# A change to a kernel

A Trainium2 kernel in Tile. Each change is traced through the code before it is run; then its result is given, and at the end why.

## The inputs

From the reference program:

~~~python
D_MODEL = 1024
BATCH = 1
SEQ = 1024
DEPTH = 1
DEC_BATCH = 1
DEC_SEQ = 64
PAST_LEN = 1024
CHUNK = 64
EPS = 1e-6
NEG_INF = -1e30
RET_HEADS = 4
RET_DK = 256
RET_DV = D_MODEL // RET_HEADS
ROPE_BASE = 10000.0
SWA_HEADS = 16
SWA_KV_HEADS = 2
SWA_GROUP = SWA_HEADS // SWA_KV_HEADS
SWA_HD = 64
WINDOW = 128
WIN_CHUNKS = WINDOW // CHUNK
REL_BUCKETS = 32
REL_MAX_DIST = 128
N_MEM = 256
MEM_HEADS = 4
MEM_HD = D_MODEL // MEM_HEADS
D_FF = -(-(8 * D_MODEL) // (3 * 256)) * 256
SPLIT_SIZES = (RET_HEADS * RET_DK, RET_HEADS * RET_DK, RET_HEADS * RET_DV, RET_HEADS * RET_DV,
               SWA_HEADS * SWA_HD, SWA_KV_HEADS * SWA_HD, SWA_KV_HEADS * SWA_HD, D_MODEL, D_MODEL)
SPLIT_OFFS = tuple(int(o) for o in np.cumsum(SPLIT_SIZES)[:-1])
D_IN = sum(SPLIT_SIZES)
kernel_name = 'hybrid_retention_swa_stream_step'
~~~

The reference program's inputs, by name, type and shape:

~~~text
x_prompt: float32 [1, 1024, 1024]
x_sample: float32 [1, 64, 1024]
cache_ret_state: float32 [1, 1, 4, 256, 256]
cache_swa_k: float32 [1, 1, 128, 2, 64]
cache_swa_v: float32 [1, 1, 128, 2, 64]
cache_mem_k: float32 [1, 1, 256, 4, 256]
cache_mem_v: float32 [1, 1, 256, 4, 256]
mem_prompt: float32 [1, 256, 1024]
rel_bias: float32 [32, 16]
g_attn: float32 [1, 1024]
w_in: float32 [1, 1024, 7424]
w_ret_out: float32 [1, 1024, 1024]
w_swa_out: float32 [1, 1024, 1024]
w_mix_out: float32 [1, 1024, 1024]
swa_sinks: float32 [1, 16]
g_cross: float32 [1, 1024]
g_mem: float32 [1, 1024]
w_cq: float32 [1, 1024, 1024]
w_mk: float32 [1, 1024, 1024]
w_mv: float32 [1, 1024, 1024]
w_co: float32 [1, 1024, 1024]
g_ffn: float32 [1, 1024]
w_gate: float32 [1, 1024, 2816]
w_up: float32 [1, 1024, 2816]
w_down: float32 [1, 2816, 1024]
g_final: float32 [1024]
~~~

## The kernel

This version passes the check below. Parts that the changes do not touch are left out, as marked.

~~~python
import math
from contextlib import ExitStack, contextmanager, nullcontext
import numpy as np
import concourse.bacc as bacc
import concourse.bass as bass
import concourse.tile as tile
from concourse import mybir
from concourse.bass_utils import run_bass_kernel_spmd
F32 = mybir.dt.float32
F32R = mybir.dt.float32r
AF = mybir.ActivationFunctionType
ALU = mybir.AluOpType
# ... lines 13 to 15 left out
P = 128
D = 1024
KT = D // P
SEQ = 1024
SMP = 64
T = SEQ + SMP
# ... lines 22 to 24 left out
NBLK = SEQ // BLK
# ... lines 26 to 31 left out
NPAIR = 8
NKEY = 192
KC = SEQ + P + SMP
# ... lines 35 to 37 left out
def shape_constants():
# ... lines 39 to 48 left out
    dmask = np.zeros((H, P, BLK + P + SMP), f32)
# ... lines 50 to 52 left out
    for h in range(H):
# ... lines 54 to 57 left out
        dmask[h, :SMP, BLK + P:] = m[:SMP, :SMP]
# ... lines 59 to 86 left out
    def tile(self, name, dt=F32R, slot=None):
        if slot is None:
            slot, self.next = self.next, (self.next + 1) % KT
        return self.pool.tile([P, 2, T], dt, tag=f"slot{slot}", name=name)
class Kernel:
    def __init__(self, nc, tc, io, decay):
        self.nc, self.tc, self.io, self.decay = nc, tc, io, decay
# ... lines 94 to 96 left out
    def load(self, out, in_):
        return self.nc.sync.dma_start(out, in_).ins
    def store(self, out, in_):
        return self.store_by.dma_start(out, in_).ins
    def split(self, src, hi, lo):
        self.last_cast = self.nc.scalar.copy(hi, src).ins
        return self.nc.vector.tensor_tensor(out=lo, in0=src, in1=hi.bitcast(F32), op=ALU.subtract).ins
    def unit(self, src, blocks, width=P, room=None):
        return self.unit_parts(self.unit_raw(src, blocks, width, room), blocks, width)
    def unit_raw(self, src, blocks, width=P, room=None):
        raw = room() if room else self.wp.tile([P, 1024], F32, tag="raw", bufs=2, name="raw")
        self.loaded = self.load(raw[:, :blocks * width].rearrange("p (a b) -> p a b", b=width), src)
        return raw
    def unit_parts(self, raw, blocks, width=P):
        parts, per = [], 512 // width
        for a in range(0, blocks, per):
            w = min(per, blocks - a) * width
            q = self.new_op()
            self.split(raw[:, a * width:a * width + w], q[:, 0, :w], q[:, 1, :w])
# ... lines 116 to 125 left out
    def mm3(self, ps, wh, wl, xh, xl, start, stop):
        mm = self.nc.tensor.matmul
        mm(ps, wh, xh, start=start, stop=False)
        mm(ps, wh, xl, start=False, stop=False)
        self.last_mm = mm(ps, wl, xh, start=False, stop=stop).ins
    def dense(self, unit, xs, c0, n):
        ps = self.dense_psum()
        nk = len(xs)
        for k in range(nk):
            self.mm3(ps[:, :n], *unit[k], xs[k][:, 0, c0:c0 + n], xs[k][:, 1, c0:c0 + n], k == 0, k == nk - 1)
# ... lines 136 to 141 left out
    def weight_ops(self, raws, n=512, skip=()):
# ... lines 143 to 147 left out
        def put(name, src):
# ... lines 149 to 151 left out
            self.lows[name] = self.split(src, q[:, 0, :n], q[:, 1, :n])
# ... lines 153 to 177 left out
    def multiply(self, ps, w, xs, first=True, last=True):
        mm = self.nc.tensor.matmul
        for k, x in enumerate(xs):
            ks = slice(k * P, (k + 1) * P)
            start, stop = first and k == 0, last and k == len(xs) - 1
            for c in range(2):
                cs = slice(c * HC, (c + 1) * HC)
                mm(ps[:, c, :HC], w[:, 0, ks], x[:, 0, cs], start=start, stop=False)
                mm(ps[:, c, :HC], w[:, 0, ks], x[:, 1, cs], start=False, stop=False)
            for c in range(2):
                self.last_mm = mm(ps[:, c, :HC], w[:, 1, ks], x[:, 0, c * HC:(c + 1) * HC], start=False, stop=stop).ins
# ... lines 189 to 194 left out
    def plain_weights(self, raws, n=512):
        w = {}
        for j in range(2):
            for i in range(2):
                q = w[i, j] = self.new_op()
                self.split(raws[i][:, j * n:(j + 1) * n], q[:, 0, :n], q[:, 1, :n])
        return w
    def plain(self, w, x, emit, early=None, second=None):
        ps = {}
        def part(i, t, j):
            if j == 0:
                ps[i, t] = self.bank_pair()
            return self.multiply(ps[i, t], w[i, j], x[f"B{j + 1}{t + 1}"], j == 0, j == 1)
        for i, t in ((0, 0), (1, 0), (0, 1)):
            part(i, t, 0)
        if early is not None:
            with self.tc.issue_after(self.last_mm):
# ... lines 212 to 214 left out
        for i, t in emits:
            out.append(part(i, t, 1))
            if second is not None and len(out) == 1:
                second(emit(i, t, out[0], None))
        with self.tc.issue_after(self.last_mm):
# ... lines 220 to 222 left out
        part(1, 1, 0)
        emit(1, 1, part(1, 1, 1), None)
    def strassen(self, w, x, emit, part=False, before=None):
# ... lines 226 to 231 left out
        if before is not None:
            ps = self.product(w, x, "P2", "B21")
            self.added = add(u2, self.product(w, x, "P6", "T2"), u1).ins
            before()
            emit(0, 0, ps, u1)
        else:
            if part:
# ... lines 239 to 242 left out
        self.added = add(u5, self.product(w, x, "P5", "T1"), u2).ins
# ... lines 244 to 247 left out
        emit(1, 0, None if part else self.product(w, x, "P4", "T4"), u3)
    def gained(self, dst, c0, n, src, g, k):
        nc = self.nc
        hi, lo = dst[:, 0, c0:c0 + n], dst[:, 1, c0:c0 + n]
        nc.scalar.mul(hi, src, g[:, k:k + 1])
        nc.vector.scalar_tensor_tensor(lo, src, g[:, k:k + 1], hi.bitcast(F32), ALU.mult, ALU.subtract)
    def add_square(self, acc, src, first, pool, n):
        nc = self.nc
        if first:
            nc.scalar.activation(acc, src, AF.Square)
        else:
            sq = pool.tile([P, 384], F32, tag="sq", bufs=1, name="sq")
            nc.scalar.activation(sq[:, :n], src, AF.Square)
# ... lines 261 to 264 left out
    def rsqrt_steps(self, out, ps, count, root, times):
# ... lines 266 to 277 left out
        if times is not None:
            self.last_step = nc.vector.tensor_tensor(out=out, in0=out, in1=times, op=ALU.mult).ins
# ... lines 280 to 303 left out
    def spread_both(self, outs, rs):
        pb = self.bank_pair()
        for i, (out, r) in enumerate(zip(outs, rs)):
            for j, (a, w) in enumerate(self.spans(out.shape[1])):
                self.last_mm = self.nc.tensor.matmul(pb[:, i, a:a + w], r[:, j:j + 1].broadcast_to([P, P]), self.ident,
                                                     start=True, stop=True).ins
        for i, out in enumerate(outs):
            self.spreaded = self.nc.scalar.copy(out, pb[:, i, :out.shape[1]]).ins
    def run(self):
        nc, tc, io = self.nc, self.tc, self.io
        with ExitStack() as ctx:
            cp = ctx.enter_context(tc.tile_pool(name="const", bufs=1, reuse_waits="tile"))
            self.np = ctx.enter_context(tc.tile_pool(name="norm", bufs=1, reuse_waits="tile"))
            dp = ctx.enter_context(tc.tile_pool(name="scratch", bufs=1, reuse_waits="tile", space=DRAM))
# ... lines 318 to 330 left out
            self.sinks = cp.tile([P, NPAIR], F32, name="sinks")
# ... lines 332 to 341 left out
            self.d_skv = dp.tile([2, P, T], F32, name="d_skv")
            self.d_sq = dp.tile([NPAIR // 2, P, 17, 2, 64], F32, name="d_sq")
            with ExitStack() as sctx:
                self.rings = [Ring(sctx.enter_context(tc.tile_pool(name=f"ring{i}", bufs=1, reuse_waits="tile", side="right")))
# ... lines 346 to 375 left out
    def busy(self, count):
        ps = self.bank_pair()[:, 0, :P]
        for i in range(count):
            self.last_mm = self.nc.tensor.matmul(ps, self.ones, self.ones, start=True, stop=True).ins
    def start_phase(self, ctx):
        nc, tc, io = self.nc, self.tc, self.io
        g = self.gains[:, 0, :]
        xg = self.ring_tiles(0, KT // 2, "xg", F32)
# ... lines 384 to 412 left out
    def token_squares(self):
        nc, tags = self.nc, ("kt", "vb", "st", "ks", "qs")
        for i in range(9):
            w = P if i < 8 else SMP
# ... lines 417 to 419 left out
    def token_roots(self):
        for r in (self.rtok[:, :8], self.rtok[:SMP, 8:]):
            self.rsqrt(r, r, D)
    def spread_roots(self):
        for c0, n in ((0, 512), (512, 512), (1024, SMP)):
# ... lines 425 to 430 left out
    def memory_phase(self, mp):
        nc, tc, io = self.nc, self.tc, self.io
# ... lines 433 to 452 left out
        for m in range(KT):
# ... lines 454 to 456 left out
            self.store(self.d_mk[m // 2, :, m % 2, :], o)
            self.store(io["o_mk"][m], o)
            yield
        for h in range(H):
# ... lines 461 to 465 left out
            for t in range(2):
# ... lines 467 to 472 left out
                self.store(self.d_mv[h, :, t, :], o)
                self.store(io["o_mv"][t * P:(t + 1) * P, h * 256:(h + 1) * 256], o)
            yield
    def bias_table(self):
        nc, io = self.nc, self.io
# ... lines 478 to 485 left out
        self.store(self.d_rb.rearrange("h (r i c) -> (h r) i c", r=8, i=4),
                   rb.rearrange("p a b -> p (a b)").unsqueeze(1).broadcast_to([P, 4, 512]))
        row = self.np.tile([P, 16], F32, tag="row", bufs=1, name="row")[:1]
        self.load(row, io["sinks"])
        ps = self.norm_psum("ps")
        nc.tensor.matmul(ps[:, :16], self.ones[:1, :], row, start=True, stop=True)
        for e in range(2):
            rows = slice(e * 64, (e + 1) * 64)
            nc.vector.tensor_copy(self.sinks[rows, :], ps[rows, :16].rearrange("p (a b) -> p a b", b=2)[:, :, e])
        self.minus = self.np.tile([P, 16], F32, tag="row", bufs=1, name="minus")[:, :NPAIR]
        nc.vector.tensor_scalar(self.minus, self.sinks, -1.0, None, ALU.mult)
    def project_phase(self):
        nc, tc, io = self.nc, self.tc, self.io
        with ExitStack() as ctx:
# ... lines 500 to 510 left out
            flat = lambda o: o.rearrange("p b c -> p (b c)")
# ... lines 512 to 514 left out
            def taken(ps, sb):
                o = staged()
                if sb is None:
                    self.last_copy = nc.scalar.copy(o, ps).ins
                else:
                    nc.vector.tensor_tensor(out=o, in0=ps, in1=sb, op=ALU.add)
                return flat(o)
# ... lines 522 to 535 left out
            def rotated(w, h, j, before=None):
                done = {}
                def emit(i, t, ps, sb):
# ... lines 539 to 543 left out
                    sa, sb = flat(staged()), flat(staged())
# ... lines 545 to 551 left out
                    self.store(self.d_qkv[j, 2 * h, :, half(t)], a)
                    self.store(self.d_qkv[j, 2 * h + 1, :, half(t)], b)
                self.strassen(w, self.ops, emit, before=before)
            def values(w, h, by=self.strassen):
                def emit(i, t, ps, sb):
                    self.stores.append(self.load(self.d_qkv[2, 2 * h + i, :, half(t)], taken(ps, sb)))
                by(w, self.ops, emit)
            pair = lambda w, h: self.load_ops([io[w][2 * h + i] for i in range(2)])
            def queries(p):
                def put(i, t, o):
                    d = self.d_sq[p, :, :, i, :]
                    r = lambda x: x.rearrange("p (c q) -> p c q", q=64)
                    if t == 0:
                        self.store(d[:, 0:8, :], r(o[:, :512]))
                        self.store(d[:, 8, 0:32], o[:, 512:])
                    else:
                        self.store(d[:, 8, 32:64], o[:, :32])
                        self.store(d[:, 9:17, :], r(o[:, 32:]))
# ... lines 570 to 575 left out
            with tc.issue_after(self.x_loaded):
                raws = self.load_raws([io["w_k"][i] for i in range(2)])
            with tc.issue_after(self.cast), tc.issue_after(self.low), tc.issue_after(self.copied):
# ... lines 579 to 581 left out
            def last_operand():
# ... lines 583 to 585 left out
            with ExitStack() as rctx:
# ... lines 587 to 590 left out
                for h in range(H):
                    if h:
                        rotated(pair("w_k", h), h, 1)
                    else:
                        rotated(first, h, 1, last_operand)
                        added = self.added
                    if h == 0:
                        with tc.issue_after(added):
# ... lines 599 to 610 left out
                    if h == 1:
                        self.later.append(self.bias_table)
                project(self.load_ops((io["w_sk"], io["w_sv"])), lambda i, t, o: self.store(self.d_skv[i, :, half(t)], o))
# ... lines 614 to 616 left out
            for idx, w, act in ((1, "w_ga", AF.Sigmoid), (0, "w_rg", AF.Silu), (2, "w_gb", AF.Sigmoid)):
                for m in range(0, KT, 2):
# ... lines 619 to 627 left out
                    store = nc.gpsimd.dma_start if (idx, m) == (2, KT - 2) else nc.scalar.dma_start if idx else self.store
                    put = lambda i, t, o, idx=idx, m=m, store=store: store(self.d_gate[idx][m + i, :, half(t)], o)
                    other = None if idx else lambda i, m=m: self.d_ret[m + i]
                    with tc.issue_after(project(pair(w, m // 2), put, act, other)):
                        for i in range(steps.pop(0)):
                            if (idx, m, i) == (0, 6, 0):
                                with tc.issue_after(self.last_mm):
# ... lines 635 to 660 left out
    def retention(self, h):
        nc, io = self.nc, self.io
        mm = nc.tensor.matmul
        ra = self.ra
        dm = ra.tile([P, BLK + P + SMP], F32, tag="dm", bufs=1, name="dm")
        self.load(dm, io["c_dmask"][h])
        g256, g64 = float(self.decay[h][0]), float(self.decay[h][1])
        src = lambda j, c0, n: self.d_qkv[j, 2 * h:2 * h + 2, :, c0:c0 + n].rearrange("t p c -> p t c")
# ... lines 669 to 674 left out
        for b in range(NBLK):
            c0 = b * BLK
            ks, qs, vf = pair("ks"), aside("qs"), new("vf")
            kraw, qraw = ks[:, 1].bitcast(F32), qs[:, 1].bitcast(F32)
            self.load(kraw, src(1, c0, BLK))
            self.load(vf, src(2, c0, BLK))
            self.load(qraw, src(0, c0, BLK))
# ... lines 682 to 688 left out
            self.split(kraw, ks[:, 0], ks[:, 1])
            self.split(qraw, qs[:, 0], qs[:, 1])
# ... lines 691 to 697 left out
            pss = self.bank("pss")
            for jt in range(2):
                js = slice(jt * P, (jt + 1) * P)
                for dt in range(2):
                    self.mm3(pss[:, jt, :], ks[:, 0, dt, js], ks[:, 1, dt, js], qs[:, 0, dt, :], qs[:, 1, dt, :],
# ... lines 703 to 706 left out
            for jt, first, a, n in ((0, 0, 0, BLK), (1, P, BLK, BLK - P)):
                nc.vector.scalar_tensor_tensor(sf[:, a:a + n], pss[:, jt, first:], self.rtok[:, 2 * b + jt:2 * b + jt + 1],
                                               dm[:, a:a + n], ALU.mult, ALU.mult)
            self.split(sf, ss[:, 0], ss[:, 1])
# ... lines 711 to 732 left out
            if b < NBLK - 1:
                st = pair("st")
                self.split(state, st[:, 0], st[:, 1])
            self.ret_out(h, po, 2 * b, c0, BLK)
        self.store(io["o_rsp"][h].rearrange("(t p) e -> p t e", p=P), state)
        s0, vf = new("state"), new("vf")
        small = ra.tile([P, 5, SMP], F32, tag="sf", bufs=1, name="small")
        kf, qf, sf = small[:, :2], small[:, 2:4], small[:, 4]
        self.load(s0, io["cstate"][h].rearrange("(t p) e -> p t e", p=P))
        vf = vf[:, :, :SMP]
        for j, x in ((1, kf), (2, vf), (0, qf)):
            self.load(x, src(j, SEQ, SMP))
        kv = ra.tile([P, 2, BLK], F32, tag="kt", bufs=1, name="kvs")
        pk = self.turned(kf, SMP)
        nc.vector.tensor_scalar(kv[:SMP, 0, :], pk[:SMP, 0, :], self.tok[:SMP, 0, h, 8:], None, ALU.mult)
        pv = self.turned(vf, SMP)
        nc.vector.tensor_scalar(kv[:SMP, 1, :], pv[:SMP, 0, :], self.rtok[:SMP, 8:], None, ALU.mult)
        pss = self.bank("psss")
        for dt in range(2):
            self.last_mm = mm(pss[:SMP, 0, :SMP], kf[:, dt, :], qf[:, dt, :], start=dt == 0, stop=dt == 1).ins
        self.run_later()
        nc.vector.scalar_tensor_tensor(sf[:SMP], pss[:SMP, 0, :SMP], self.rtok[:SMP, 8:], dm[:SMP, BLK + P:],
                                       ALU.mult, ALU.mult)
        po = self.bank("pos")
        for dt in range(2):
            mm(po[:SMP, 0, :], qf[:, dt, :], s0[:, dt, :], start=dt == 0, stop=False)
        mm(po[:SMP, 0, :], sf[:SMP], kv[:SMP, 1, :], start=False, stop=True)
        pkv = self.bank("pkvs")
        for dt in range(2):
            mm(pkv[:, dt, :], kv[:SMP, 0, dt * P:(dt + 1) * P], kv[:SMP, 1, :], start=True, stop=True)
        nc.vector.scalar_tensor_tensor(s0, s0, g64, pkv, ALU.mult, ALU.add)
        self.store(io["o_rss"][h].rearrange("(t p) e -> p t e", p=P), s0)
        self.ret_out(h, po, 8, SEQ, SMP)
    def ret_out(self, h, po, t0, c0, n):
# ... lines 767 to 772 left out
            nc.scalar.activation(o[:w, i, :], po[:w, i, :], AF.Square, accum_out=v[:, i:i + 1])
        nc.scalar.copy(o[:w, :nt], po[:w, :nt])
        ts = slice(t0, t0 + nt)
        nc.vector.tensor_tensor(out=v, in0=v, in1=self.tok[:w, 2, h, ts], op=ALU.mult)
        self.rsqrt(r, v, 1, times=self.tok[:w, 1, h, ts])
        for i in range(nt):
            nc.scalar.mul(o[:w, i, :], o[:w, i, :], r[:, i:i + 1])
        def turn():
            with self.tc.issue_after(self.last_mm):
                pb = self.bank("pb")
                for i in range(nt):
                    for et in range(2):
                        nc.tensor.transpose(pb[:, et, i * P:i * P + w], o[:w, i, et * P:(et + 1) * P], self.ident[:w, :w])
                turned = ra.tile([P, 2, BLK], F32, tag="ot", bufs=1, name="ret_t")
                nc.vector.tensor_copy(turned[:, :, :n], pb[:, :, :n])
                self.store(self.d_ret[2 * h:2 * h + 2, :, c0:c0 + n].rearrange("t p c -> p t c"), turned[:, :, :n])
        self.later.append(turn)
    def load_raws(self, srcs):
        raws = []
        for src in srcs:
            raw = self.wp.tile([P, 1024], F32, tag="raw", bufs=2, name="raw")
            self.load(raw.rearrange("p (k m) -> p k m", m=P), src)
            raws.append(raw)
        return raws
    def load_ops(self, srcs):
        return self.weight_ops(self.load_raws(srcs))
    def stage_tiles(self):
        return [t[:, i, j * HALF:(j + 1) * HALF].rearrange("p (b c) -> p b c", b=2)
                for t in self.ring_tiles(0, 2, "stage", F32) for i in range(2) for j in range(2)]
    def swa_phase(self):
        with ExitStack() as ctx:
            filler = []
            def fill():
                pieces = self.filler()
                yield [pieces] * 2
                yield [pieces] * 4
                count, steps, done = 48 - 10, 2 * 17, 0
                for i in range(steps):
                    goal = count * (i + 1) // steps
                    yield [pieces] * (goal - done)
                    done = goal
                yield [pieces] * 8
            self.store_by = self.nc.gpsimd
            self.swa(ctx, fill())
            self.store_by = self.nc.sync
    def in_order(self, emit):
        with self.tc.issue_after(self.last_mm):
            return emit()
    def pieces(self, unit, xs, c0, n):
        ps = self.dense_psum()
        nk = len(xs)
        for k in range(nk):
            x = xs[k][:, :, c0:c0 + n]
            self.mm3(ps[:, :n], *unit[k], x[:, 0], x[:, 1], k == 0, k == nk - 1)
            if k == nk // 2 - 1:
                yield
        yield ps[:, :n]
    def swa(self, ctx, fill):
        nc, tc, io = self.nc, self.tc, self.io
        if True:
            sw = self.sw = ctx.enter_context(tc.tile_pool(name="sw", bufs=5, reuse_waits="tile"))
# ... lines 834 to 846 stand in the diff
                    n = min(P, KC - lo)
                    pt = self.dense_psum()
                    self.last_mm = nc.tensor.transpose(pt[:n, :P], vT[:, lo:lo + n], self.ident).ins
                    vt = vtok[lo] = vts.pop(0)
                    nc.scalar.copy(vt[:n, :], pt[:n, :P])
                return vtok[lo]
            rows = [slice(v * 64, v * 64 + 64) for v in range(2)]
            units = [(v, i) for v in range(2) for i in range(2)]
            halves = [(c, hf) for c in range(17) for hf in range(2)]
            live, outs = {}, {}
            def keys(c):
                kc = SEQ + P + SMP - NKEY if c == 16 else (c - 2) * 64
                j0 = 0 if c == 16 or c >= 2 else (2 - c) * 64
# ... lines 860 to 873 stand in the diff
                ps = pss[:, :, :2 * NKEY].rearrange("p v (i n) -> p v i n", n=NKEY)
                bs = bias.rearrange("p (v h i) n -> p v h i n", v=2, h=2)
                nm = sw.tile([P, 2, 2], F32, tag="nm", name="nm")
                for v, i in units:
                    u = quad(self.minus)[:, v, i:i + 1]
                    nc.vector.tensor_tensor_reduce(t[:, v, i, :nk], ps[:, v, i, :nk], bs[:, v, hf, i, j0:], -0.125, u,
                                                   ALU.add, ALU.min, nm[:, v, i:i + 1])
                den = sw.tile([P, 2, 2], F32, tag="den", name="den")
                es = sw.tile([P, 2, 2], F32, tag="es", name="es")
                ready = nc.vector.tensor_tensor(out=es, in0=snk, in1=nm, op=ALU.add).ins
                for v, i in units:
                    nc.scalar.activation(t[:, v, i, :nk], t[:, v, i, :nk], AF.Exp, bias=nm[:, v, i:i + 1], scale=-1.0,
                                         accum_out=den[:, v, i:i + 1])
                self.marks.append((ready, nc.scalar.activation(es, es, AF.Exp).ins))
                nc.vector.tensor_tensor(out=den, in0=den, in1=es, op=ALU.add)
                nc.vector.reciprocal(den, den)
                p, n, e = t.rearrange("p v i n -> p (v i) n")[:, :, :min(nk, P)], min(nk, P), None
                nc.gpsimd.tensor_tensor(out=p, in0=p, op=ALU.mult,
                                        in1=den.rearrange("p v i -> p (v i)").unsqueeze(2).broadcast_to([P, 4, n]))
                if nk == NKEY:
                    e = sw.tile([P, 2, 2, 64], F32, tag="e", bufs=4, name="e")
                    for v in range(2):
# ... lines 896 to 901 stand in the diff
                    live[c] = [values(ks + k0) for k0 in ((0, 64, P) if nk == NKEY else (0,))]
                (t, e), vt = live.pop((c, hf)), live[c]
                n = min(P, nk)
                pp = pw.tile([P, 512], F32, tag="pt0", name="pp")
                for j, (v, i) in enumerate(units):
                    self.last_mm = nc.tensor.transpose(pp[:n, j * P:(j + 1) * P], t[:, v, i, :n], self.ident).ins
                if hf == 0:
                    live[c, "T"] = [self.pw2.tile([P, 2, 512], F32, tag="pT0", name="pT"), self.pw2.tile([P, 512], F32, tag="pT1", name="pT")]
                pT = live[c, "T"][0][:n]
                nc.scalar.copy(pT[:, :, hf * 256:(hf + 1) * 256], pp[:n, :].rearrange("p (v i) -> p v i", v=2))
                cs = [slice(h * 256, (h + 1) * 256) for h in range(2)]
                parts = [[(h, v, vt[0][:n], pT[:, v, cs[h]]) for h in range(2) for v in range(2)]]
                if nk == NKEY:
                    pp = pw.tile([P, 512], F32, tag="pt1", name="pp")
                    for i in range(2):
                        x = e[:, i].rearrange("p r k -> p (r k)")
                        self.last_mm = nc.tensor.transpose(pp[:, i * P:(i + 1) * P], x, self.ident).ins
                    pT = live[c, "T"][1]
                    nc.vector.tensor_copy(pT[:, hf * 256:(hf + 1) * 256], pp[:, :256])
                    parts.append([(h, r ^ h, vt[2 - r][rows[r]], pT[rows[r], cs[h]]) for h in range(2) for r in (h, 1 - h)])
                live[c, "parts"] = parts
            def weigh(c, hf):
                if hf == 0:
                    return
                parts = live.pop((c, "parts"))
                po = pout.tile([P, 2, 512], F32, tag="out", name="pout")
                for j, part in enumerate(parts):
                    for h, v, val, pT in part:
                        self.last_mm = mm(po[rows[v], h, :256], val[:, rows[v]], pT, start=j == 0, stop=j == len(parts) - 1).ins
                if c % 2 == 0:
                    outs["osb"] = sw.tile([P, KT, 2, 64], F32, tag="osb", bufs=2, name="osb")
                osb = outs["osb"]
                nc.vector.tensor_copy(osb[:, :, c % 2, :].rearrange("p (h m) q -> p h m q", h=2),
                                      po[:, :, :256].rearrange("p h (m q) -> p h m q", q=64))
                if c % 2 == 1 or c == 16:
                    n = 128 if c % 2 == 1 else 64
                    c0 = (c // 2) * P
                    for m in range(0, KT, 4):
                        self.store(self.d_swa[m:m + 4, :, c0:c0 + n].rearrange("m p c -> p m c"),
                                   osb[:, m:m + 4].rearrange("p m a q -> p m (a q)")[:, :, :n])
            n = len(halves)
            for i in range(-2, n):
                if i > 0:
                    self.in_order(lambda: weigh(*halves[i - 1]))
                if i + 2 < n:
                    self.in_order(lambda: scores(*halves[i + 2]))
                if i >= 0:
                    self.in_order(lambda: turn(*halves[i]))
                for pieces in next(fill):
                    self.in_order(lambda: next(pieces, None))
# ... lines 952 to 960 stand in the diff
            self.in_order(lambda: weigh(*halves[n - 1]))
# ... lines 962 to 975 stand in the diff
                self.loaded = self.load(self.bias[e * 64:(e + 1) * 64], src)
# ... lines 977 to 982 stand in the diff
        self.load(dst[:, SEQ + P:], self.d_skv[i, :, SEQ:])
    def ld(self):
        self.lds.append(self.lds.pop(0))
        return self.lds[-1]
    def first_loads(self):
        nc, (c0, n) = self.nc, CH[0]
        after, self.first = self.loaded, []
        raw = self.unit_raw(self.io["w_ret_out"][0], KT)
        for k in range(KT):
            a = self.ld()[:, :n]
            with self.tc.issue_after(after):
                self.last_operand = self.load(a, self.d_gate[0][k, :, c0:c0 + n])
            r = self.rets[k][:, :, c0:c0 + n]
            self.first.append((a, r[:, 0], r[:, 1]))
            nc.scalar.copy(r[:, 0], a)
        qs = [self.new_op() for i in range(2)]
        for i, q in enumerate(qs):
            a = raw[:, i * 512:(i + 1) * 512]
            nc.scalar.copy(q[:, 0], a)
            self.first.insert(i * 5, (a, q[:, 0], q[:, 1]))
        self.first_out = [(q[:, 0, i:i + P], q[:, 1, i:i + P]) for q in qs for i in range(0, 512, P)]
    def first_low(self):
        with self.tc.issue_after(self.marks[0][0]):
            for a, hi, lo in self.first:
                self.nc.vector.tensor_tensor(out=lo, in0=a, in1=hi.bitcast(F32), op=ALU.subtract)
    def later_operands(self, c0, n, ks):
        a, b = self.marks[-1]
        with self.tc.issue_after(a), self.tc.issue_after(b):
            for k in ks:
                x = self.ld()[:, :n]
# ... lines 1013 to 1022 stand in the diff
        n = len(units)
        groups = [range(lead)] if lead else []
        groups += [range(m, m + 1) for m in range(lead, n - tail)] + [range(n - tail, n)]
        for ms in groups:
            us = [units[m]() for m in ms]
            for c in chunks:
                for m, u in zip(ms, us):
                    yield m, u, c
    def filler(self):
        nc, tc, io = self.nc, self.tc, self.io
        if True:
            ld, rets = self.ld, self.rets
            self.first_low()
            us, h = self.first_units, H - 1
            for t in range(2):
                ps = self.dense_psum()
                for k in range(KT):
                    x = self.ms[k][:, :, t * P:(t + 1) * P]
                    self.mm3(ps[:, :256], x[:, 0], x[:, 1], *us[k // 4][k % 4], k == 0, k == KT - 1)
                    if k == 3:
                        yield
                o = ld()[:, :256]
                with tc.high_priority():
                    self.values_out = nc.vector.tensor_scalar(o, ps[:, :256], self.mtok[:, t:t + 1], None, ALU.mult).ins
                nc.gpsimd.dma_start(self.d_mv[h, :, t, :], o)
                nc.gpsimd.dma_start(io["o_mv"][t * P:(t + 1) * P, h * 256:(h + 1) * 256], o)
                yield
            self.mem.close()
            self.pw2 = self.mem.enter_context(tc.tile_pool(name="pw2", bufs=2, reuse_waits="tile", side="right"))
            with tc.issue_after(self.values_out):
                units = {0: self.first_out, 1: self.unit(io["w_ret_out"][1], KT)}
            order = [(m, c) for c in range(3) for m in range(2)] + [(m, c) for m in range(2, KT) for c in range(3)]
            halves = [range(4), range(4, KT)]
            extra = {2: (1, 0), 3: (1, 1), 5: (2, 0), 7: (2, 1)}
            step = 0
            for m, c in order:
                c0, n = CH[c]
                if m not in units:
                    if m == 2:
                        with tc.issue_after(first[0]), tc.issue_after(first[1]):
                            units[m] = self.unit(io["w_ret_out"][m], KT)
                    else:
                        units[m] = self.unit(io["w_ret_out"][m], KT)
                u, g = units[m], ld()
                self.load(g[:, :n], self.d_gate[1][m, :, c0:c0 + n])
                for ps in self.pieces(u, rets, c0, n):
                    if step in extra:
                        i, j = extra.pop(step)
                        self.later_operands(*CH[i], halves[j])
                    step += 1
                    if ps is None:
                        yield
                ins = nc.vector.tensor_tensor(out=g[:, :n], in0=ps, in1=g[:, :n], op=ALU.mult).ins
                if step == 6:
                    first = self.marks[-1]
                self.store(self.d_mix[m, :, c0:c0 + n], g[:, :n])
                yield
    def merge_swa(self):
        nc, tc, io = self.nc, self.tc, self.io
        with ExitStack() as ctx:
# ... lines 1083 to 1087 left out
            swas = self.ring_tiles(0, KT, "swa")
            for c0, n in CH:
                for k in range(KT):
                    a = ld()
                    self.load(a[:, :n], self.d_swa[k, :, c0:c0 + n])
                    self.split(a[:, :n], swas[k][:, 0, c0:c0 + n], swas[k][:, 1, c0:c0 + n])
            mixs = self.ring_tiles(1, KT, "mix")
            for m, u, (c0, n) in self.m_major(unit("w_swa_out"), CH, lead=2):
# ... lines 1096 to 1101 left out
                self.split(a[:, :n], mixs[m][:, 0, c0:c0 + n], mixs[m][:, 1, c0:c0 + n])
            self.xs = self.ring_tiles(0, KT, "xc")
            for m, u, (c0, n) in self.m_major(unit("w_mix_out"), CH):
# ... lines 1105 to 1109 left out
                self.store(self.d_h[0][m, :, c0:c0 + n], x)
# ... lines 1111 to 1113 left out
                if m == KT - 1:
                    root = self.root[:, c0 // 384, :]
                    self.later.append(lambda acc=acc, root=root: self.to_rstd(acc, acc, root=root))
    def cross_phase(self):
        nc, tc, io = self.nc, self.tc, self.io
        mm = nc.tensor.matmul
        with ExitStack() as ctx:
            cp = ctx.enter_context(tc.tile_pool(name="cp", bufs=1, reuse_waits="tile"))
            pc = ctx.enter_context(tc.tile_pool(name="pc", bufs=1, reuse_waits="tile", space=PSUM))
# ... lines 1123 to 1125 left out
            def small_softmax(ps, rows, units, p):
                nm = cp.tile([P, 2], F32, tag="nm", bufs=2, name="cnm")
                den = cp.tile([P, 2], F32, tag="den", bufs=2, name="cden")
                nc.vector.tensor_reduce(nm[:rows, :units], ps[:rows, :units, :], AX.X, ALU.max)
                nc.vector.tensor_scalar(nm[:rows, :units], nm[:rows, :units], -1.0 / 16, None, ALU.mult)
                for i in range(units):
                    nc.scalar.activation(p[:rows, i, :], ps[:rows, i, :], AF.Exp, bias=nm[:rows, i:i + 1], scale=1.0 / 16,
                                         accum_out=den[:rows, i:i + 1])
                nc.vector.reciprocal(den[:rows, :units], den[:rows, :units])
                for i in range(units):
                    nc.vector.tensor_scalar(p[:rows, i, :], p[:rows, i, :], den[:rows, i:i + 1], None, ALU.mult)
            def attend(h):
                us = [self.unit(io["w_cq"][2 * h + i], KT) for i in range(2)]
                hl = []
                for src in (self.d_mk, self.d_mv):
                    raw = t2("mraw")
                    self.load(raw, src[h])
                    s = cp.tile([P, 2, 2, 256], F32R, tag=f"m{len(hl)}", bufs=1, name="mkv")
                    self.split(raw, s[:, 0], s[:, 1])
                    hl.append(s)
                mk, mv = hl
                outs[h] = self.ring_tiles(1, 2, "co")
                for c0, n in CQ:
# ... lines 1149 to 1153 left out
                    self.split(qf, qs[:, 0], qs[:, 1])
                    if n > 256:
                        qsm = cp.tile([P, 2, SMP], F32, tag="qsm", bufs=1, name="qsm")
                        for i in range(2):
                            nc.vector.tensor_tensor(out=qsm[:, i, :], in0=ps[i][:, 256:n], in1=self.rstd[:, SEQ:T], op=ALU.mult)
                    pss = pc.tile([P, 2, 256], F32, tag="s", bufs=2, name="css")
                    for t in range(2):
                        for dt in range(2):
                            q = qs[:, :, dt, t * P:(t + 1) * P]
                            self.mm3(pss[:, t, :], q[:, 0], q[:, 1], mk[:, 0, dt, :], mk[:, 1, dt, :], dt == 0, dt == 1)
                    p = t2("p")
                    small_softmax(pss, P, 2, p)
# ... lines 1166 to 1170 left out
                    self.split(pt, pT[:, 0], pT[:, 1])
# ... lines 1172 to 1177 left out
                    for dt in range(2):
                        o = outs[h][dt]
                        self.split(po[:, dt, :], o[:, 0, c0:c0 + 256], o[:, 1, c0:c0 + 256])
# ... lines 1181 to 1183 left out
                pss = pc.tile([P, 2, 256], F32, tag="s", bufs=2, name="csss")
                for dt in range(2):
                    mm(pss[:SMP, 0, :], qsm[:, dt, :], ck[:, dt, :], start=dt == 0, stop=dt == 1)
                p = t2("ps")
                small_softmax(pss, SMP, 1, p)
                pt = pc.tile([P, 2, 256], F32, tag="t", bufs=1, name="cpts")
                for kt in range(2):
                    nc.tensor.transpose(pt[:, kt, :SMP], p[:SMP, 0, kt * P:(kt + 1) * P], self.ident[:SMP, :SMP])
                pT = cp.tile([P, 2, SMP], F32, tag="pTs", bufs=1, name="cpTs")
                nc.vector.tensor_copy(pT, pt[:, :, :SMP])
                po = pc.tile([P, 2, 256], F32, tag="o", bufs=2, name="cpos")
                for dt in range(2):
                    for kt in range(2):
                        mm(po[:, dt, :SMP], cv[:, kt, dt * P:(dt + 1) * P], pT[:, kt, :], start=kt == 0, stop=kt == 1)
                for dt in range(2):
                    o = outs[h][dt]
                    self.split(po[:, dt, :SMP], o[:, 0, SEQ:T], o[:, 1, SEQ:T])
# ... lines 1201 to 1203 left out
    def cross_out_phase(self):
        nc, tc, io = self.nc, self.tc, self.io
        with ExitStack() as ctx:
# ... lines 1207 to 1210 left out
            xg = self.ring_tiles(0, KT // 2, "xg", F32)
# ... lines 1212 to 1215 left out
            for m, u, (c0, n) in self.m_major(units, CH, tail=2):
# ... lines 1217 to 1223 left out
                self.store(self.d_h[1][m, :, c0:c0 + n], x)
# ... lines 1225 to 1228 left out
                if m == KT - 1:
                    root = self.root[:, c0 // 384, :]
                    def first(acc=acc, root=root):
                        rs.append(self.some_rstd(acc, times=root))
                    norms.append((first, lambda acc=acc, i=len(norms): self.spread(acc, rs[i])))
# ... lines 1234 to 1237 left out
    def op_tiles(self, ring, names):
        for a in range(0, len(names), 2):
            quad = {}
            for nm in names[a:a + 2]:
                slots = [(self.rings[ring].next + i) % KT for i in range(2)]
                self.rings[ring].next = (slots[1] + 1) % KT
                self.slots[nm] = ring, slots
                self.new_operand(nm)
    def new_operand(self, name):
        ring, slots = self.slots[name]
        ts = [self.rings[ring].tile(name, slot=i) for i in slots]
# ... lines 1249 to 1252 left out
    def put_op(self, name, k, src):
        o = self.ops[name][k]
        return self.split(src, o[:, 0], o[:, 1])
# ... lines 1256 to 1281 left out
    def early_second(self, copied):
        qs = [self.quarters(k) for k in range(4)]
        with self.tc.issue_after(self.low), self.tc.issue_after(self.cast), self.tc.issue_after(copied):
# ... lines 1285 to 1287 left out
    def early_sums(self):
        qs = [self.quarters(k) for k in range(4)]
        with self.tc.issue_after(self.lows["P6"]), self.tc.issue_after(self.cast):
            for k, (_, b12, _, _) in enumerate(qs):
                self.put_op("T1", k, b12)
        with self.tc.issue_after(self.lows["P5"]):
            for k, (b11, _, _, b22) in enumerate(qs):
                self.put_sum("T3", k, b11, b22, b11)
    def early_last(self):
        self.op_tiles(0, ("T4",))
        with self.tc.issue_after(self.added):
# ... lines 1299 to 1305 left out
    def last_sums(self):
        with self.tc.issue_after(self.spreaded):
# ... lines 1308 to 1316 left out
        nc, tc, io = self.nc, self.tc, self.io
# ... lines 1318 to 1328 left out
    def gate_up(self, pairs):
        nc, io = self.nc, self.io
# ... lines 1331 to 1333 left out
        def roots_then_sums():
            self.last_roots()
            with self.tc.issue_after(self.last_step):
# ... lines 1337 to 1340 left out
        flat = lambda h: h.rearrange("p b c -> p (b c)")
        self.ahead = {}
        for n, fs in enumerate(pairs):
# ... lines 1344 to 1347 left out
            def save(name, src, n=n):
                self.store(self.d_op[OPS.index(name), n], src)
# ... lines 1350 to 1356 left out
            def up(i, t, ps, sb, h=h, save=save, n=n):
# ... lines 1358 to 1360 left out
                h[i, t] = o = flat(o)
# ... lines 1362 to 1416 left out
    def down(self, starts):
        nc, io = self.nc, self.io
        self.rings[0].next = (self.rings[0].next - 2) % KT
        stage = self.ring_tiles(0, 2, "y", F32)
# ... lines 1421 to 1441 left out
        for gi, g in enumerate(GROUPS):
            last = gi == len(GROUPS) - 1
            f0, n = starts[gi], g * P // 2
            for m in range(0, KT, 2):
# ... lines 1446 to 1450 left out
                with self.tc.issue_after(self.loaded) if m == 2 and not last else nullcontext():
# ... lines 1452 to 1478 left out
        for m in range(0, KT, 2):
# ... lines 1480 to 1483 left out
            q = self.rings[ring].tile("wb", slot=slots[m // 2 % 2])
            self.last_queued = self.split(raw[:, :2 * n], q[:, 0, :2 * n], q[:, 1, :2 * n])
            rest += [(m + i, q[:, :, i * n:(i + 1) * n], self.ops[("B21", "T4")[i]]) for i in range(2)]
        self.finish(y, rest)
    def queued(self, emit):
        with self.tc.issue_after(self.last_queued):
            self.last_queued = emit().ins
    def finish(self, y, rest):
# ... lines 1492 to 1496 left out
        def product(c, m, q, xs):
            ps = bank()[:, :HC]
            for k, x in enumerate(xs):
                ks = slice(k * P, (k + 1) * P)
                x = x.rearrange("p a (b c) -> p a b c", b=2)[:, :, c]
                self.mm3(ps, q[:, 0, ks], q[:, 1, ks], x[:, 0], x[:, 1], k == 0, k == len(xs) - 1)
# ... lines 1503 to 1514 left out
        def sums(c, *more):
# ... lines 1516 to 1518 left out
            for i, (a, w) in enumerate(spans):
                for j, x in enumerate(parts):
                    self.last_mm = nc.tensor.matmul(ps[:, i, :], x[:, a:a + w], self.ones[:, :2], start=j == 0,
                                                    stop=j == len(parts) - 1).ins
# ... lines 1523 to 1529 left out
        def spread(c, copied=True):
            r, spans, _ = factors[c]
            for part in ((0, 2), (2, 5)) if len(spans) > 4 else ((0, len(spans)),):
                pb = bank()
                a0, a1 = spans[part[0]][0], spans[part[1] - 1][0] + P
                for i in range(*part):
                    at = spans[i][0] - a0
                    self.last_mm = nc.tensor.matmul(pb[:, at:at + P], r[:, i:i + 1].broadcast_to([P, P]), self.ident,
                                                    start=True, stop=True).ins
# ... lines 1539 to 1554 left out
        for j in range(2 * KT):
            c, m = divmod(j, KT)
# ... lines 1557 to 1587 left out
        rows = [k for k in range(KT) if k not in spare]
        for i, k in zip((2, 4, 7), spare):
            rows.insert(i, k)
        for i, k in enumerate(rows):
# ... lines 1592 to 1612 left out
def kernel(**inputs):
# ... lines 1614 to 1624 left out
    part = [w[:, offs[i]:offs[i + 1]] for i in range(9)]
    arr["w_q"] = tiles(part[0])
    arr["w_k"] = tiles(part[1])
    arr["w_v"] = tiles(part[2])
    arr["w_rg"] = tiles(part[3])
    arr["w_sq"] = tiles(part[4].reshape(D, 2, 8, 64).transpose(0, 2, 1, 3).reshape(D, D))
    arr["w_sk"] = tiles(part[5])[0]
    arr["w_sv"] = tiles(part[6])[0]
    arr["w_ga"] = tiles(part[7])
    arr["w_gb"] = tiles(part[8])
# ... lines 1635 to 1640 left out
    arr["sinks"] = a["swa_sinks"]
    arr["cstate"] = a["cache_ret_state"][0, 0]
    arr["ckT"] = a["cache_swa_k"][0, 0].reshape(P, P).T
    arr["cvT"] = a["cache_swa_v"][0, 0].reshape(P, P).T
# ... lines 1645 to 1648 left out
    io = {k: nc.dram_tensor(k, v.shape, mybir.dt.from_np(v.dtype), kind="ExternalInput").ap() for k, v in arr.items()}
    outs = {
        "o_y": (KT, P, T), "o_rsp": (H, 256, 256), "o_rss": (H, 256, 256),
        "o_sk": (2, P, P), "o_sv": (2, P, P), "o_mk": (KT, P, NMEM), "o_mv": (NMEM, D),
    }
    for k, s in outs.items():
        io[k] = nc.dram_tensor(k, s, F32, kind="ExternalOutput").ap()
# ... lines 1656 to 1658 left out
    sk, sv = np.asarray(r["o_sk"]), np.asarray(r["o_sv"])
    kvt = lambda t: np.ascontiguousarray(t.T).reshape(1, 1, P, 2, 64)
    return (
        y[:SEQ].reshape(1, SEQ, D),
        y[SEQ:].reshape(1, SMP, D),
# ... lines 1664 to 1669 left out
~~~

## The check

Each version is built for the chip and then run in the instruction-level simulator with its race detector on. The run must end, and the outputs must be finite and agree with the reference within bounds. A version can fail by a data race, a semaphore race, a deadlock, NaN or inf, wrong values, a read of memory that it has not written, or a refusal by the build. The simulator fills memory that was never written with NaN and refuses most reads of bytes that still belong to an earlier tile. Tile gives a tile its slot at its first write; tiles of one tag take their slots in the order in which the code first writes them, while other ready work may be reordered; a deadlock over slots is found when the kernel is built.

## Change 1, to the kernel above

~~~diff
--- before.py
+++ after.py
@@ -834,13 +834,14 @@
             pout = ctx.enter_context(tc.tile_pool(name="po", bufs=1, reuse_waits="tile", space=PSUM))
             pw = ctx.enter_context(tc.tile_pool(name="pw", bufs=1, reuse_waits="tile", space=PSUM))
             mm = nc.tensor.matmul
-            flat, kT, bias, qTs, sinks = self.flat, self.kT, self.bias, self.qTs, self.sinks
-            vT = flat[5][:, :KC]
-            vts = [flat[4][:, i * P:(i + 1) * P] for i in range(17)] + [flat[0][:, KC + i * P:KC + (i + 1) * P] for i in range(3)]
+            flat, bias, sinks = self.flat, self.bias, self.sinks
+            vT = self.kT
+            vts = [flat[s][:, a + i * P:a + (i + 1) * P] for s, a, n in ((5, 0, 17), (4, 1664, 4)) for i in range(n)]
             def keep():
-                for src, o in ((kT, "o_sk"), (vT, "o_sv")):
-                    self.store(io[o][0], src[:, SEQ - P:SEQ])
-                    self.store(io[o][1], src[:, SEQ + SMP:KC])
+                for i, o, cache in ((0, "o_sk", "ckT"), (1, "o_sv", "cvT")):
+                    self.store(io[o][0], self.d_skv[i, :, SEQ - P:SEQ])
+                    self.store(io[o][1][:, :P - SMP], io[cache][:, SMP:])
+                    self.store(io[o][1][:, P - SMP:], self.d_skv[i, :, SEQ:])
             vtok = {}
             def values(lo):
                 if lo not in vtok:
@@ -860,14 +861,13 @@
                 return kc + j0, j0, NKEY - j0
             def scores(c, hf):
                 ks, j0, nk = keys(c)
-                if hf == 0 and c % 4 == 0 and 0 < c < 13:
-                    self.load_queries(qTs, c + 4)
-                qT = qTs[c // 4 % 2]
                 pss = pw.tile([P, 2, 512], F32, tag="s", name="pss")
+                q, k = [x[(2 * c + hf) % 3] for x in self.qhl], [x[:, ks:ks + nk] for x in self.khl]
                 for i in range(2):
-                    for v in range(2):
-                        self.last_mm = mm(pss[:, v, i * NKEY:i * NKEY + nk], qT[rows[v], 2 * hf + i, c % 4, :],
-                                          kT[rows[v], ks:ks + nk], start=True, stop=True).ins
+                    for a, b in ((0, 0), (0, 1), (1, 0)):
+                        for v in range(2):
+                            self.last_mm = mm(pss[:, v, i * NKEY:i * NKEY + nk], q[a][rows[v], i, :], k[b][rows[v], :],
+                                              start=a + b == 0, stop=a == 1).ins
                 quad = lambda x: x.rearrange("p (v h i) -> p v h i", v=2, h=2)[:, :, hf, :]
                 snk = quad(sinks)
                 t = sw.tile([P, 2, 2, NKEY], F32, tag="t", name="t")
@@ -896,6 +896,7 @@
                         nc.gpsimd.tensor_tensor(out=e[:, :, v ^ hf, :], in0=t[:, v, :, P:], op=ALU.mult,
                                                 in1=den[:, v, :].unsqueeze(2).broadcast_to([P, 2, 64]))
                 live[c, hf] = t, e
+                self.split_queries(2 * c + hf + 2)
             def turn(c, hf):
                 ks, j0, nk = keys(c)
                 if hf == 0:
@@ -952,9 +953,10 @@
                 if i == -2:
                     with tc.high_priority(), tc.issue_after(self.last_operand):
                         self.tokens(vT, 1, "cvT")
-                if i == 2:
+                if i == -1:
                     with tc.issue_after(self.last_operand):
-                        self.load_queries(qTs, 4)
+                        for c in range(2, 6):
+                            self.load_queries(c)
                 if i == 8:
                     with tc.issue_after(self.last_operand):
                         keep()
@@ -962,14 +964,22 @@
             for pieces in next(fill):
                 self.in_order(lambda: next(pieces, None))
     def begin_swa(self):
-        tc, flat = self.tc, [t.rearrange("p a b -> p (a b)") for t in self.ring_tiles(0, KT, "swin", F32)]
+        tc = self.tc
+        flat = [self.rings[0].tile(f"swin{i}", F32R if i in (2, 3) else F32).rearrange("p a b -> p (a b)") for i in range(KT)]
+        part = lambda *rows: [flat[s][:, a + i * w:a + (i + 1) * w] for s, a, n, w in rows for i in range(n)]
         self.flat, self.kT = flat, flat[0][:, :KC]
-        self.bias = flat[2][:, :NPAIR * NKEY].rearrange("p (a b) -> p a b", b=NKEY)
-        self.qTs = [t[:, :16 * 2 * 64].rearrange("p (i c e) -> p i c e", i=4, c=4) for t in (flat[1], flat[7])]
-        self.lds = [t[:, i * 384:(i + 1) * 384] for t in (flat[3], flat[6]) for i in range(5)]
+        self.khl = [flat[i][:, :KC] for i in (2, 3)]
+        self.qhl = [[t.rearrange("p (i e) -> p i e", i=2) for t in part((i, KC, 3, 256))] for i in (2, 3)]
+        self.qraw = [t.rearrange("p (i e) -> p i e", i=4) for t in part((1, 1536, 1, 512), (4, 0, 1, 512), (7, 0, 4, 512))]
+        self.lds = part((0, KC, 2, 384), (6, 0, 5, 384), (4, 512, 3, 384))
+        self.bias = flat[1][:, :NPAIR * NKEY].rearrange("p (a b) -> p a b", b=NKEY)
+        self.split_done = []
         with tc.high_priority():
             self.tokens(self.kT, 0, "ckT")
-            self.load_queries(self.qTs, 0)
+            self.load_queries(0)
+            for a, b in ((0, 256), (256, KC)):
+                self.split(self.kT[:, a:b], self.khl[0][:, a:b], self.khl[1][:, a:b])
+                self.split_queries(a // 256)
             for e in range(2):
                 src = self.d_rb.rearrange("(p e) c -> e c p", e=2)[e, 63:63 + 64 * 255, :]
                 src = src.rearrange("(i c) p -> i p c", c=255)[:, :, :NKEY]
@@ -977,6 +987,8 @@
         self.rets = [self.rings[1].tile(f"ret{k}", slot=i) for k, i in enumerate((0, 1, 4, 5, 6, 7, 2, 3))]
         self.marks = []
         self.first_loads()
+        with tc.issue_after(self.last_operand):
+            self.load_queries(1)
     def tokens(self, dst, i, cache):
         self.load(dst[:, :SEQ], self.d_skv[i, :, :SEQ])
         self.load(dst[:, SEQ:SEQ + P], self.io[cache])
@@ -1013,10 +1025,16 @@
                 with self.tc.issue_after(self.last_operand):
                     self.last_operand = self.load(x, self.d_gate[0][k, :, c0:c0 + n])
                 self.split(x, self.rets[k][:, 0, c0:c0 + n], self.rets[k][:, 1, c0:c0 + n])
-    def load_queries(self, qTs, c):
-        nq = min(4, 17 - c)
-        src = self.d_sq[:, :, c:c + nq].rearrange("i p c a q -> p i (c a q)")
-        self.load(qTs[c // 4 % 2][:, :, :nq, :].rearrange("p i c e -> p i (c e)"), src)
+    def load_queries(self, c):
+        if c < 17:
+            self.load(self.qraw[c % 6], self.d_sq[:, :, c].rearrange("i p a q -> p i (a q)"))
+    def split_queries(self, j):
+        c, hf = divmod(j, 2)
+        if c < 17 and j >= len(self.split_done):
+            self.split_done.append(j)
+            self.split(self.qraw[c % 6][:, 2 * hf:2 * hf + 2, :], self.qhl[0][j % 3], self.qhl[1][j % 3])
+            if hf:
+                self.load_queries(c + 6)
     def ring_tiles(self, i, n, what, dt=F32R):
         return [self.rings[i].tile(f"{what}{k}", dt) for k in range(n)]
     def m_major(self, units, chunks, tail=3, lead=0):
~~~

### Trace

1. Hunks in order.
 - swa head: `vT` becomes `self.kT`; `vts` comes from flat[5] and the end of flat[4]; `keep` copies from `d_skv` and the cache inputs.
 - scores: F32 single products become three F32R products from `qhl` and `khl` into the same `pss` banks; `load_queries(qTs, ...)` goes.
 - end of scores: `self.split_queries(2 * c + hf + 2)`.
 - loop: loads for c = 2..5 move to `i == -1`.
 - begin_swa: new layout of the eight `swin` tiles, two of them F32R; key split, first query splits, `load_queries(1)`.
 - helpers: `load_queries(c)` and `split_queries(j)`.

2. Layout. Each flat row has 2*T = 2176 elements and KC = 1216.
 - flat[0]: kT 0..1216, lds 1216..1984.
 - flat[1]: bias 8*192 = 1536, qraw 1536..2048.
 - flat[2], flat[3]: khl 0..1216, qhl 1216..1984.
 - flat[4]: qraw 0..512, lds 512..1664, vts 1664..2176, ending exactly at the row.
 - flat[5]: 17*128 = 2176, also exact.
 - flat[6]: 1920. flat[7]: 2048.
 No two ranges overlap except vT on kT. The lds count is 2+5+3 = 10, as before (5 from each of two tiles); qraw is 1+1+4 = 6, matching `c % 6`; qhl is 3 per part, matching `j % 3`.

3. Are 21 `vts` enough? For c = 0..15 `values` gets lo = 0, 64, ..., 960 (16 values); c = 16 has ks = 1024 and adds 1024, 1088, 1152. That is 19 pops of 21. At lo = 1152, n = 64, inside KC.

4. vT over kT. The key splits in begin_swa read kT over (0,256) and (256,1216), the whole width. `self.tokens(vT, 1, "cvT")` at `i == -2` comes later in the code, writes the same tile, and so is a write after those reads, which Tile orders for both the ACT copy and the DVE subtract. Does anything read keys from kT afterwards? Scores now uses `k = [x[:, ks:ks + nk] for x in self.khl]`, and `keep` no longer reads kT. The first vT read is `values` in `turn` at i = 0, after the load. The alias holds.

5. `keep`. Before, the second output was columns 1088..1216: cache columns 64..128, then 64 tokens of the sample. Now `[:, :64]` takes `io[cache][:, 64:]` and `[:, 64:]` takes `d_skv[i, :, 1024:1088]`, 64 wide. The first output takes 896..1024. These are DRAM to DRAM copies of one dtype on the gpsimd queue, to distinct bytes. `d_skv` was stored in the projection phase and stays in the outer pool. Same values as before.

6. Query shapes. `d_sq[:, :, c]` is [4, P, 2, 64], rearranged to [P, 4, 128]; qraw is 512 wide with i=4, so [P, 4, 128]. The split takes two of four rows, [P, 2, 128], into qhl [P, 2, 128]. Row 2*hf+i of the old indexing becomes row i after the split at 2*hf, so the same query meets the same bias.

7. Who writes each query before its read?
 - begin_swa: load 0, splits j = 0 and 1; j = 1 has hf = 1, so load 6 goes into qraw[0] after both reads of it. Then load 1.
 - i = -2: scores(0,0) reads qhl[0]; split j = 2 reads qraw[1] (loaded) into qhl[2].
 - i = -1: scores(0,1) reads qhl[1]; split j = 3 writes qhl[0], whose reader precedes it; load 7 to qraw[1]. Then loads 2..5.
 - i = 0: scores(1,0) reads qhl[2]; split j = 4 needs c = 2, loaded in the trip before.
 - Middle: scores(6,0) is s = 12, reading qhl[0], filled by j = 12 in trip s = 10 from qraw[0], which holds load 6.
 - Last: scores(16,1) is s = 33; j = 35 gives c = 17, skipped. Load c = 16 was issued at the split of c = 10, hf = 1.
 `len(self.split_done)` equals j at every call, so no split is skipped.

8. Could rotation by three overwrite a live query? Scores s reads s%3, then split s+2 writes (s+2)%3 = (s-1)%3, read last by scores s-1. The write follows that read in code, and Tile places the wait.

9. Matmuls. Per i the order is (0,0), (0,1), (1,0), v inner. start is true only at (0,0), stop only at (1,0). v picks the bank: `pss[:, v, ...]` with 512 F32 per bank. The Trainium skill states that a first matmul clears the written bits of its whole bank on the quadrants it writes, not the data. For i = 1 that clear lands after i = 0's three products are complete, and columns 192.. are disjoint from 0..192; data of i = 0 survives. Two groups open together (v = 0, 1) sit in different banks. The row tiles at partitions 0 and 64 never write one bank, so the row-tile collision the skill warns of does not arise here.

10. Operand legality. Stationary [64, 128], moving [64, nk] with nk = 64, 128 or 192, both F32R, both starting at 0 or 64. hi comes from an ACT copy into F32R, lo from a DVE subtract into F32R, as in `mm3` operands. The Trainium skill does not give a limit on K = 64 for this dtype; that is the least documented operand. The DVE subtract has inputs at partition 0, so start quadrants agree. Accuracy follows the hi/lo three-product scheme, dropping only lo*lo.

11. Circular waits? The split of j = 2 on DVE and ACT needs load 1, which follows `last_operand`, the last gate load in first_loads. The eight gate loads together need flat[0], flat[6] and flat[4] slots, whose earlier tenants are ring 0 tiles used before begin_swa. Nothing in that chain waits on scores: `first_low` waits on `marks[0][0]`, but the loads do not wait on `first_low`, as eight of ten lds are taken and none is reused before it. Load 6 under high priority waits on splits j = 0 and 1, which need only load 0. `issue_after` in `in_order` binds PE instructions only, so the loads and splits inside scores gain no edge. The ring's tags keep one tile each in slot order. Some of ring 0's earlier tenants are in lines left out.

12. Weighing. The bytes, rotation, aliases and accumulation flags close on printed lines. The riskiest new access is the vT load over kT; it closes because both `self.split(self.kT[:, a:b], ...)` calls precede it in code and all later key reads go through `khl`. Remaining doubt is the K = 64 F32R operand and unseen slot tenants. The forecast is that this version passes.

Verdict before the run: it passes the check (chance of passing: 82 in 100).

### Result

The version passed the check.

## Why change 1 passed

A near version read memory that it had not written, or went out of bounds:

~~~text
RuntimeError: Attempt to read data for sbuf tensor swin4_9670 (id: 814) accessed memory that's potentially conflicting with
  - T4_625 (line 90, 
~~~

From that version to this one:

~~~diff
--- before.py
+++ after.py
@@ -956,8 +956,6 @@
                 if i == -1:
                     with tc.issue_after(self.last_operand):
-                        for c in range(1, 6):
+                        for c in range(2, 6):
                             self.load_queries(c)
-                    self.split_queries(2)
-                    self.split_queries(3)
                 if i == 8:
                     with tc.issue_after(self.last_operand):
@@ -990,4 +988,6 @@
         self.marks = []
         self.first_loads()
+        with tc.issue_after(self.last_operand):
+            self.load_queries(1)
     def tokens(self, dst, i, cache):
         self.load(dst[:, :SEQ], self.d_skv[i, :, :SEQ])
~~~

The easiest break is a query split that reads `qraw` before its load. `scores` ends with `self.split_queries(2 * c + hf + 2)`, so scores(0,0) at i = -2 already splits j = 2 from `qraw[1]`, and scores(0,1) at i = -1 splits j = 3 from it. By `part((1, 1536, 1, 512), (4, 0, 1, 512), ...)`, `qraw[1]` is the start of flat[4], tile `swin4`.

The passing version issues `self.load_queries(1)` at the end of `begin_swa`, ahead of both splits. Tile then orders the reads after that write.

The near version put c = 1 into `range(1, 6)` at i == -1, which stands after the `scores` call of that trip. Its extra `self.split_queries(2)` and `self.split_queries(3)` did nothing: both numbers were already in `split_done`, so the test `j >= len(self.split_done)` was false. The early reads thus met bytes never written for `swin4`. The message names `swin4` against `T4`, the earlier tenant. It does not print the reading instruction. In the printed code the splits of j = 2 and j = 3 are the only reads of `swin4` bytes with no earlier write, and j = 2 comes first; the eighth gate load in `first_loads` also lies in flat[4], but it is written before its copy reads it.

The rule comes from the message and the code: a read needs an earlier write in code order, since Tile cannot order it after a later one. Loads 2 to 5 at i == -1 suffice, as c = 2 is first split at i = 0.

The trace in hindsight. The forecast was right. Step 7 decided it: it put "Then load 1" in begin_swa ahead of "split j = 2 reads qraw[1] (loaded)", which is the order the near version lacked.

One claim in step 7 is false: "`len(self.split_done)` equals j at every call". At the call with j = 35 the list holds 34 entries, j = 0 to 33; that call stops at `c < 17`. No split is lost.

Step 12 named the vT load over kT as the riskiest access; the near version broke at a query split whose load came too late. The run settles the doubts on the K = 64 F32R operand and on the unseen slot tenants for the build and simulator; a chip run is not run. Step 11 rested in part on left-out lines about ring 0's tenants.

To carry over. When a change prefetches work ahead of a pipelined loop, run the prologue trips and check that each buffer's first load stands in the code before its first read. A guard that skips repeated calls can make a later call do nothing.
